# A change to a kernel

A Trainium2 kernel in raw Bass. Each change is traced through the code before it is run; then its result is given, and at the end why.

## The inputs

From the reference program:

~~~python
D_MODEL = 1024
BATCH = 1
SEQ = 256
DEPTH = 2
N_MIXERS = 2
N_RET = (DEPTH + 1) // 2
N_LRU = DEPTH // 2
RET_HEADS = D_MODEL // 256
RET_DK = 256
RET_DV = 2 * RET_DK
RET_QK_W = RET_HEADS * RET_DK
RET_V_W = RET_HEADS * RET_DV
RET_CHUNK = 128
ROPE_BASE = 10000.0
LRU_WIDTH = 1536
LRU_BLOCK = 256
LRU_BLOCKS = LRU_WIDTH // LRU_BLOCK
LRU_CONV = 4
LRU_C = 8.0
D_FF = ((8 * D_MODEL // 3 + 255) // 256) * 256
NORM_EPS = 1e-6
DEPTH_2 = 1
GRID_W = 64
CTX_LEN = 256
D_SSD = D_MODEL
SSD_HEADDIM = 64
SSD_HEADS = D_SSD // SSD_HEADDIM
SSD_GROUPS = 4
SSD_HEADS_PER_GROUP = SSD_HEADS // SSD_GROUPS
SSD_STATE = 128
CONV_W = 5
CHUNK = 128
CONV_DIM = D_SSD + 2 * SSD_GROUPS * SSD_STATE
D_FOURIER = D_MODEL // 2
FOURIER_GROUPS = 4
FOURIER_CH = D_FOURIER // FOURIER_GROUPS
D_MIX = D_SSD + D_FOURIER
D_PROJ = D_SSD + CONV_DIM + 2 * SSD_HEADS + D_FOURIER
N_EXPERT_GROUPS = 4
EXPERTS_PER_GROUP = 8
N_EXPERTS = N_EXPERT_GROUPS * EXPERTS_PER_GROUP
TOP_K_INNER = 2
def setup_inputs(seed=0):
    out = dict(first_inputs(seed))
    for name, value in second_inputs(seed + 1).items():
        if name != "x":
            out[name + "_2"] = value
    return out
def setup_inputs(seed=0):
    import zlib
    import numpy as np
    out = dict(_drawn_inputs(seed))
    spreads = {}
    factors = {'lru_gate_b': 14.461,
     'ctx_2': 4.232,
     'norm1_2': 2.885,
     'conv_b_2': 8.0,
     'd_skip_2': 200.0,
     'ssd_norm_2': 3.546,
     'b_rg_2': 21.957,
     'b_re_2': 18.345,
     'norm2_2': 3.251}
    for name, (base, spread) in spreads.items():
        noise = np.random.default_rng([zlib.crc32(name.encode()), seed]).standard_normal(out[name].shape)
        drawn = base * np.exp(spread * noise) if base else spread * noise
        out[name] = jnp.asarray(drawn.astype(out[name].dtype))
    for name, factor in factors.items():
        out[name] = (out[name] * factor).astype(out[name].dtype)
    return out
~~~

## The kernel

This version passes the check below. Parts that the changes do not touch are left out, as marked.

~~~python
from contextlib import ExitStack
import numpy as np
import concourse.bass as bass
from concourse import mybir
F32 = mybir.dt.float32
F32R = mybir.dt.float32r
I32 = mybir.dt.int32
ALU = mybir.AluOpType
ACT = mybir.ActivationFunctionType
AX_X = mybir.AxisListType.X
P = 128
T = 256
D = 1024
KD = D // P
EPS = 1e-6
HEADS, DK, DV = 4, 256, 512
KV = HEADS * DV // P
LW = 1536
KL = LW // P
# ... lines 20 to 23 left out
SH, SP_, SG_, SN = 16, 64, 4, 128
KX, KB = D // P, SG_ * SN // P
CONV = 5
CPAD = CONV // 2
ND = 2 * SH
FG = 4
NG, NJ, FE = 4, 8, 512
NE = NG * NJ
KE = FE // P
CAP = 64
UNIT = 4096
BPU = UNIT // P
BPC = 8
CHUNK = BPC * P
SPLIT = 3
RING = 6
ROT = 6
STAT, MODB = 6, 7
STRIP = 32
# ... lines 43 to 46 left out
        ("eps", 1), ("desc", NJ), ("forward", 1), ("backward", 1), ("fold", 2)]
VOFF, _n = {}, 0
for _name, _w in _VEC:
    VOFF[_name] = (_n, _w)
    _n += _w
NVEC = _n
# ... lines 53 to 60 stand in the diff
        UNIT_AT[_name, _first + _i] = _n + _i
    _n += _count
DENSE = _n
DENSE_SLOTS = 5
SLOT = [u % DENSE_SLOTS for u in range(DENSE)]
# ... lines 66 to 77 left out
CHUNK_UNIT = [(UNIT_AT[_name, _i * BPC // BPU], _i * BPC % BPU * P) for _name, (_f, _c) in CHUNK_AT.items()
# ... lines 79 to 81 left out
TILE, _seq = {}, []
def _tiles(name, n):
    _seq.extend((name, i) for i in range(n))
# ... lines 85 to 90 left out
for _kind, _h in (("s", 0), ("s", 1), ("o", 0), ("s", 2), ("o", 1), ("t", 0), ("s", 3), ("o", 2), ("t", 1), ("o", 3),
                  ("mod", 0), ("t", 2), ("t", 3)):
# ... lines 93 to 108 left out
_tiles("ffn_out1", 4)
_mod(10, 11)
TURN_LAG = 3
for _m in range(KX + KB):
    _seq.append(("ssd_in", _m))
    if _m >= TURN_LAG:
        _seq.append(("turn", _m - TURN_LAG))
_tiles("ssd_dt", 1)
for _m in range(KB):
# ... lines 118 to 143 stand in the diff
for _n, _item in enumerate(_seq):
    TILE[_item] = _n
def two_blocks(nc, a, out):
    ctx = ExitStack()
    with ctx:
        def sb(name, shape, dt=F32):
# ... lines 150 to 154 left out
        def sem(name):
            return ctx.enter_context(nc.semaphore(name))
        ps = ctx.enter_context(nc.psum_tensor("ps", [P, 8, 512], F32))
# ... lines 158 to 160 left out
        ones = sb("ones", [P, P])
# ... lines 162 to 168 left out
        mod = sb("mod", [P, 6 * KD, 2])
        coef = sb("coef", [P, 3, KD])
        csil = sb("csil", [P, KD, STRIP])
        act2 = sb("act2", [P, 2, 512])
        small = sb("small", [P, 640])
# ... lines 174 to 176 left out
        HM = sb("HM", [P, 2 * KD, T])
        SQ = sb("SQ", [P, KD, T])
        work = sb("work", [P, 13888])
        H, M = HM[:, 0:KD, :], HM[:, KD:2 * KD, :]
        flat_hm = HM[:, :, :].rearrange("p a b -> p (a b)")
        flat_sq = SQ[:, :, :].rearrange("p a b -> p (a b)")
        flat_cst = cst[:, :]
        def cut(v, *dims):
            if len(dims) == 1:
                return v
            if len(dims) == 2:
                return v.rearrange("p (a b) -> p a b", b=dims[1])
            return v.rearrange("p (a b c) -> p a b c", b=dims[1], c=dims[2])
        def at(off, *dims, of=None):
            return cut((work if of is None else of)[:, off:off + int(np.prod(dims))], *dims)
# ... lines 192 to 221 left out
        hcat = cut(flat_hm, KD, 2 * T)
        pad3 = at(0, 3, 2, T + 2 * CPAD)
        conv2 = at(1024, 2, 2, T, of=flat_sq)
        wctx = act2[:, :, 0:T]
        ctxT = at(1560, KD, T)
        xs_lat, b_lat, c_lat = at(1560, KX, T), at(3608, KB, T), at(4632, KB, T)
        xs_tok, b_tok = at(5656, 4, D), at(9752, 2, KB * P)
        mix = at(10776, KX + FG, T)
# ... lines 230 to 247 stand in the diff
        logits = at(288, 2, NG + NE)
        posP, gateP = at(7360, NE // 2 + 1, 4), at(7428, NE // 2 + 1, 4)
        msk, gw, pos1 = at(512, 2, NE), at(576, 2, NE), at(640, 2, NE)
        rt = at(704, 24, 64)
        S2, SGb, SGt = at(2240, 2, T), at(2752, 2, T), at(3264, 2, T)
# ... lines 253 to 259 left out
        bank_full = [sem(f"bank_full{i}") for i in range(ROT)]
        bank_read = [sem(f"bank_read{i}") for i in range(ROT)]
        s = {n: sem(n) for n in (
            "ld_vec", "rtok_full", "rtok_ready", "g_ready", "gate_hi", "gate_lo",  "ld_glob", "ld_ret", "ld_ssd", "ld_ctx", "ld_wdt", "ld_wfour", "ld_route",
            "ones_set", "csil_zero", "csil_ready", "w_hi_ready", "w_lo_ready", "chunk_used", "in_hi_ready", "in_lo_ready",
# ... lines 265 to 272 stand in the diff
            return ps[:, t % ROT, :]
        def await_room(pe, t):
            if t >= ROT:
                pe.wait_ge(bank_read[t % ROT], t // ROT)
        def await_full(eng, t):
            eng.wait_ge(bank_full[t % ROT], t // ROT + 1)
        def await_read(eng, t):
            eng.wait_ge(bank_read[t % ROT], t // ROT + 1)
# ... lines 281 to 300 left out
        def await_norm(eng, n):
            kind, i = NORMS[n]
            if kind == "ffn":
                await_read(eng, TILE[f"ffn_in{i}", KF - 1])
# ... lines 305 to 308 left out
            else:
                eng.wait_ge(s["h_ready"] if kind == "h" else s["x_ready"], KD * (i + 1))
        block = ctx.enter_context(nc.Block())
        @block.sync
        def _(sp):
            sp.dma_start(vec[:, :], a["vec"]).then_inc(s["ld_vec"], 16)
            for j, piece in enumerate(("x", "w", "x", "w", "x", "x", "w", "w")):
# ... lines 316 to 318 left out
                else:
                    n = (None, 0, None, 1, None, None, 2, 3)[j]
                    part = slice(n * CHUNK, (n + 1) * CHUNK)
                    sp.dma_start(ring[0][:, part], a["dense"][0][:, part]).then_inc(first_in[n], 16)
# ... lines 323 to 342 left out
            sp.wait_ge(s["route_ready"], 1)
# ... lines 344 to 351 left out
            sp.wait_ge(s["h_ready"], KD * 5)
# ... lines 353 to 355 left out
        def _(pool):
# ... lines 357 to 368 left out
            def sum_squares(i):
                for j in range(1, 4):
                    pool.wait_ge(s["sq_ready"], 4 * i + j + 1)
# ... lines 372 to 380 left out
            for j in range(KL):
                await_read(pool, TILE["lru_u", j] if j < KL // 2 else TILE["lru_y", j - KL // 2])
                v = upad[:, 2 * j:2 * j + 2, LPAD:] if j < KL // 2 else gy[:, 2 * j - KL:2 * j - KL + 2, :]
                pool.tensor_tensor(out=v, in0=v, in1=rstd2, op=ALU.mult).then_inc(s["pool_ready"], 1)
            sum_squares(3)
# ... lines 386 to 393 stand in the diff
        def _(pe):
            left = []
            def weights(name, i):
                u = UNIT_AT[name, i]
                await_unit(pe, u)
                if u:
                    left.append(slot_used[SLOT[u - 1]])
                return ring[SLOT[u]]
            def mm(o, l, r, start, stop, inc=None):
                i = pe.matmul(o, l, r, start=start, stop=stop)
                if left:
                    assert inc is None
                    i.then_inc(left.pop(), 1)
                elif inc is not None:
                    i.then_inc(inc, 1)
            def gemm(name, tile, mtiles, ktiles, src, ready=None, cols=T, per=2, first_block=0, first_tile=0):
                for m in range(mtiles):
                    t = TILE[tile, first_tile + m // per]
                    if m % per == 0:
                        await_room(pe, t)
                    for c in range(ktiles):
                        b = first_block + m * ktiles + c
                        if b % BPU == 0:
                            gemm.w = weights(name, b // BPU)
                        if m == 0 and ready is not None:
                            ready(c)
                        last = c == ktiles - 1 and (m % per == per - 1 or m == mtiles - 1)
                        mm(bank(t)[:, (m % per) * cols:(m % per + 1) * cols], gemm.w[:, (b % BPU) * P:(b % BPU + 1) * P],
                           src(c), c == 0, c == ktiles - 1, bank_full[t % ROT] if last else None)
# ... lines 423 to 433 left out
            def split_gemm(name, mtiles, ktiles, hi, lo, ready=None, tile=None, first_m=0):
                for m in range(first_m, mtiles):
                    t = TILE[tile or name, m // 2]
                    if m % 2 == 0:
                        await_room(pe, t)
# ... lines 439 to 471 left out
            def mod_rows(i):
# ... lines 473 to 478 left out
                for c in range(KD):
                    rows = slice(c % strips * STRIP, (c % strips + 1) * STRIP)
# ... lines 481 to 488 left out
            def norm_sums(squares):
                for j in range(4):
                    squares(j)
                    for c in (2 * j, 2 * j + 1):
                        mm(ps[:, STAT, 0:T], ones[:, :], SQ[:, c, :], c == 0, c == KD - 1,
                           s["stats_full"] if c == KD - 1 else None)
            def squares_of_input(i):
                return lambda j: pe.wait_ge(s["sq_ready"], 4 * i + j + 1)
# ... lines 497 to 581 left out
            for n in range(KL // 2):
# ... lines 583 to 585 left out
                for gate in range(2):
                    t = TILE["lru_gate", 2 * n + gate]
                    await_room(pe, t)
# ... lines 589 to 599 left out
            for m in range(0, KD, 2):
                await_room(pe, TILE["lru_out", m // 2])
            for n in range(3):
                w = weights("lru_out", n)
                pe.wait_ge(s["go_ready"], n + 1)
                for b in range(4 * KD):
                    c, m = (b // KD, b % KD) if n < 2 else (b % 4, b // 4)
                    t = TILE["lru_out", m // 2]
                    last = n == 2 and c == 3 and m % 2 == 1
# ... lines 609 to 620 left out
            def turn(m):
                pe.wait_ge(s["wt_ready"], m + 1)
                t = TILE["turn", m]
                await_room(pe, t)
# ... lines 625 to 628 left out
            for m in range(KX + KB):
                name, i = ("ssd_xs", m) if m < KX else ("ssd_b", m - KX)
                gemm(name, "ssd_in", 1, KD, lambda c: hcat[:, c, :],
                     (lambda c: pe.wait_ge(s["h_ready"], KD * 1 + c + 1)) if m == 0 else None, cols=2 * T, per=1,
                     first_block=i * KD, first_tile=m)
# ... lines 634 to 636 left out
            await_room(pe, t)
            pe.wait_ge(s["ld_wdt"], 16)
            for c in range(KD):
                mm(bank(t)[0:ND, :], wdt[:, c, :], hcat[:, c, :], c == 0, c == KD - 1,
                   bank_full[t % ROT] if c == KD - 1 else None)
            for m in range(KB):
                gemm("ssd_c", "ssd_in", 1, KD, lambda c: hcat[:, c, T:2 * T], per=1, first_block=m * KD,
# ... lines 644 to 651 stand in the diff
            for n, src in enumerate((a_lat[:, 0:P], a_lat[:, P:T], dtx[:, T:T + P], dtx[:, T + P:2 * T],
# ... lines 653 to 658 stand in the diff
            for g in range(SG_):
                t = TILE["state", g]
                await_room(pe, t)
                for d in range(2):
                    for tau in range(2):
# ... lines 664 to 669 stand in the diff
                    t = TILE["cb", i]
                    await_room(pe, t)
                    for j in range(2):
                        mm(bank(t)[:, j * T:(j + 1) * T], b_lat[:, i, j * P:(j + 1) * P], c_lat[:, i, :], True, True,
                           bank_full[t % ROT] if j == 1 else None)
                elif kind == "row":
                    t = TILE["row", i]
                    await_room(pe, t)
                    for d in range(2):
                        n = d * SH + i
# ... lines 680 to 728 stand in the diff
            pe.wait_ge(s["h_ready"], KD * 4)
            t = TILE["route", 0]
            for tau in range(2):
                for half in range(2):
                    tt = TILE["t_tok", 2 * tau + half]
                    await_room(pe, tt)
                    turned(tt, [H[:, 4 * half + c, tau * P:(tau + 1) * P] for c in range(4)])
            await_room(pe, t)
# ... lines 737 to 741 left out
            await_room(pe, t)
            pe.wait_ge(s["msk_ready"], 1)
# ... lines 744 to 748 left out
            for j in range(4):
                await_read(pe, TILE["t_tok", j])
            pe.wait_ge(s["route_ready"], 1)
            pe.wait_ge(s["moe_init"], 1)
            n_rounds = pe.value_load(rounds[0:1, 0:1], min_val=1, max_val=T // CAP)
            def scatter(use0, n0, par):
                for part in range(4):
                    pe.wait_ge(s["sc_free"], use0 + (n0 + max(part, 1) + 1))
# ... lines 757 to 770 left out
            with pe.Fori(0, n_rounds) as r:
                with pe.Fori(0, EXPERT_UNITS // BODY) as b:
                    turns = r * (EXPERT_UNITS // BODY) + b
                    for par in range(2):
                        pair = turns * 2 + par
                        def expert_weights(j):
                            i = EXPERT_SLOT[j]
                            pe.wait_ge(slot_full[i], turns * (16 * BODY // RING) + 16 * (DENSE_USES[i] - (i == 0) + par + 1))
                            left.append(slot_used[EXPERT_SLOT[(j - 2) % RING]])
                            return ring[i]
                        pe.wait_ge(s["xg_ready"], pair * 2 + 2)
                        for up in range(2):
                            if up:
                                pe.wait_ge(s["yp_ready"], pair + 1)
# ... lines 785 to 803 left out
                        for c in range(KE):
                            for half in range(2):
                                for e in range(2):
                                    lo = c * D + half * 512
# ... lines 808 to 814 left out
        def _(act):
            steps = [0]
            def fn(o, i, f, inc=None, **kw):
                x = act.activation(o, i, f, **kw)
                if inc is not None:
                    x.then_inc(inc, 1)
                return x
# ... lines 822 to 825 left out
            def read(t, o, f=ACT.Copy, cols=512, **kw):
                await_full(act, t)
                fn(o, bank(t)[:, 0:cols], f, bank_read[t % ROT], **kw)
            def pairs(v, j):
                return v[:, 2 * j:2 * j + 2, :].rearrange("p a b -> p (a b)")
            def squares(src, ready):
                for j in range(4):
                    ready(j)
                    fn(pairs(SQ, j), pairs(src, j), ACT.Square, s["sq_ready"])
# ... lines 835 to 955 left out
            for n in range(KL // 2):
                for gate in range(2):
                    t = TILE["lru_gate", 2 * n + gate]
                    await_full(act, t)
                    for m in range(2):
                        i = 2 * n + m
                        o = (r_tiles(i) if gate == 0 else li[:, i:i + 1, :]).rearrange("p a b -> p (a b)")
                        fn(o, bank(t)[:, m * T:(m + 1) * T], ACT.Sigmoid, bank_read[t % ROT] if m == 1 else None,
                           bias=col("lgate_b", gate * KL + i))
# ... lines 965 to 967 left out
            for n in range(3):
                for i in range(4 * n, 4 * n + 4):
                    fn(la[:, i, :], r_tiles(i)[:, 0, :], ACT.Exp, s["a_ready"] if i % 4 == 3 else None,
                       scale=nsp8[:, i:i + 1])
# ... lines 972 to 975 left out
                for i in range(4 * n, 4 * n + 4):
                    fn(r_tiles(i)[:, 0, :], r_tiles(i)[:, 0, :], ACT.Tanh, s["th_ready"] if i % 4 == 3 else None,
                       scale=sp8[:, i:i + 1])
# ... lines 979 to 998 left out
            def padded(m):
                t = TILE["ssd_in", m]
                await_full(act, t)
                if m >= 3:
                    act.wait_ge(s["conv_ready"], m - 2)
# ... lines 1004 to 1007 left out
            def silu_tile(m):
                act.wait_ge(s["conv_ready"], m + 1)
# ... lines 1010 to 1013 left out
            def turned_tile(m):
                t = TILE["turn", m]
                await_full(act, t)
# ... lines 1017 to 1027 left out
            for m in range(KB):
                padded(KX + KB + m)
                if m < TURN_LAG:
                    turned_tile(KX + KB - TURN_LAG + m)
                silu_tile(KX + KB + m - 1)
            silu_tile(KX + 2 * KB - 1)
            act.wait_ge(s["dt_dve"], 1)
            fn(dtb, dtb, ACT.Exp, s["dt_act"], scale=-1.0)
# ... lines 1036 to 1078 stand in the diff
            for tau in range(2):
                for half in range(2):
                    read(TILE["t_tok", 2 * tau + half], t_tok[:, tau, half * 512:(half + 1) * 512])
            act.wait_ge(s["exp_arg"], 1)
            fn(rt[:, 1, 0:8], rt[:, 0, 0:8], ACT.Exp, s["exp_ready"])
            act.wait_ge(s["exp_arg"], 2)
            fn(rt[:, 14, 0:2], rt[:, 13, 0:2], ACT.Exp, s["exp_ready"])
            act.wait_ge(s["route_ready"], 1)
# ... lines 1087 to 1093 left out
            with act.Fori(0, n_rounds) as r:
                with act.Fori(0, EXPERT_UNITS // BODY) as b:
                    for par in range(2):
                        pair = r * (NE // 2) + b * 2 + par
                        act.wait_ge(s["gu_full"], pair * 2 + 1)
                        fn(gs, ps[:, 0, :], ACT.Silu, s["gs_ready"])
                        act.wait_ge(s["ht_full"], pair + 1)
                        fn(hT[:, :, :].rearrange("p a b -> p (a b)"), ps[:, 0, :], ACT.Copy, s["ht_ready"])
                        gathered(pair + 2)
                        act.wait_ge(s["y_full"], pair + 1)
# ... lines 1104 to 1107 left out
        def _(dve):
# ... lines 1109 to 1113 left out
            def tt(o, x, y, op, inc=None):
                i = dve.tensor_tensor(out=o, in0=x, in1=y, op=op)
                if inc is not None:
                    i.then_inc(inc, 1)
                return i
            def ts(o, x, s1, op0, s2=None, op1=None, inc=None):
                i = dve.tensor_scalar(o, x, s1, s2, op0, op1) if op1 is not None else dve.tensor_scalar(o, x, s1, None, op0)
                if inc is not None:
                    i.then_inc(inc, 1)
                return i
            def stt(o, x, sc, y, op0, op1, inc=None):
                i = dve.scalar_tensor_tensor(out=o, in0=x, scalar=sc, in1=y, op0=op0, op1=op1)
                if inc is not None:
                    i.then_inc(inc, 1)
                return i
            MUL, ADD, SUB, MAX, EQ = ALU.mult, ALU.add, ALU.subtract, ALU.max, ALU.is_equal
# ... lines 1130 to 1139 left out
            def weights_lo(upto):
                for n in range(chunk[0], upto):
                    u, lo = CHUNK_UNIT[n]
# ... lines 1143 to 1318 left out
            dve.wait_ge(s["mod_full"], 12)
# ... lines 1320 to 1329 left out
            def conv(m):
                lo = 0 if m < KX + KB else 1
                await_read(dve, TILE["ssd_in", m])
# ... lines 1333 to 1345 left out
            await_full(dve, t)
# ... lines 1347 to 1349 left out
            await_read(dve, t)
            dve.wait_ge(s["wt_ready"], KX + 2 * KB)
            stt(dtb, dtx, -1.0, dtx, MUL, MAX, s["dt_dve"])
            dve.wait_ge(s["dt_act"], 2)
            ts(dtc, dtb, 1.0, ADD, inc=s["dt_dve"])
            dve.wait_ge(s["dt_act"], 3)
# ... lines 1356 to 1359 left out
            for half in range(2):
                lo, hi = half * T, half * T + T
                dst = dtc[:, 0:T] if half == 0 else a_lat[:, :]
                fw = dtc[:, T:2 * T]
# ... lines 1364 to 1369 left out
            ts(dtc[:, 0:T], dtc[:, 0:T], stot, SUB, -1.0, MUL, inc=s["dt_dve"])
            dve.wait_ge(s["dt_act"], 4)
            tt(dtx[:, 0:T], dtc[:, 0:T], scr[:, 0:T], MUL)
            ts(dtx[:, T:2 * T], scr[:, T:2 * T], 1.0, MUL, inc=s["dt_ready"])
            t = TILE["dt_tok", 0]
# ... lines 1375 to 1388 stand in the diff
                yx = xs_lat[:, pair, :]
                stt(yx, yx, col("d_skip", pair), bank(t)[:, 0:T], MUL, ADD, bank_read[t % ROT])
                await_read(dve, t)
                if pair == 0:
# ... lines 1393 to 1433 stand in the diff
                t = TILE["mix_out", j]
                await_full(dve, t)
                for m in range(2):
                    c = 2 * j + m
                    stt(X[:, c, :], bank(t)[:, m * T:(m + 1) * T], mod[:, 2 * KD + c, 0:1], X[:, c, :], MUL, ADD,
# ... lines 1439 to 1445 left out
            await_full(dve, t)
            bias = col("b_route", 0, NG + NE).unsqueeze(1).to_broadcast([P, 2, NG + NE])
            tt(logits[:, :, :], cut(bank(t)[:, 0:128], 2, 64)[:, :, 0:NG + NE], bias, ADD, bank_read[t % ROT])
            await_read(dve, t)
# ... lines 1450 to 1485 left out
            dve.wait_ge(s["exp_ready"], 2)
# ... lines 1487 to 1514 left out
            dve.tensor_copy(rounds[:, 0:1], rt[:, 22, 1:2]).then_inc(s["route_ready"], 1)
            dve.wait_ge(s["route_ready"], 1)
# ... lines 1517 to 1519 left out
            def scatter_add(use0, n0):
                for part in range(4):
                    dve.wait_ge(s["sc_full"], use0 + (n0 + part + 1))
# ... lines 1523 to 1531 left out
            with dve.Fori(0, n_rounds) as r:
                with dve.Fori(0, EXPERT_UNITS // BODY) as b:
                    turns = r * (EXPERT_UNITS // BODY) + b
                    for par in range(2):
                        pair = turns * 2 + par
                        select(b * 8 + 4 * par + 4, 1 - par, pair + 2)
                        scatter_add(turns * 10, 5 * par)
                        dve.wait_ge(s["gs_ready"], pair + 1)
                        dve.wait_ge(s["gu_full"], pair * 2 + 2)
                        tt(hs, gs, ps[:, 1, :], MUL, s["hs_ready"])
                        dve.wait_ge(s["sc_full"], turns * 10 + (5 * par + 5))
                        dve.tensor_copy(SGt[:, par, :], ps[:, 6 + (5 * par + 4) % 2, 0:T]).then_inc(s["sc_free"], 1)
                dve.wait_ge(s["sel_ready"], (r + 1) * (NE // 2) + 1)
                ts(posP.rearrange("p a b -> p (a b)"), posP.rearrange("p a b -> p (a b)"), float(CAP), SUB,
                   inc=s["moe_init"])
                dve.wait_ge(s["moe_init"], r + 2)
# ... lines 1548 to 1553 left out
def _units(x):
    n = -(-x.shape[1] // UNIT)
    if n * UNIT != x.shape[1]:
        x = np.concatenate([x, np.zeros((P, n * UNIT - x.shape[1]), x.dtype)], 1)
    return x.reshape(P, n, UNIT).transpose(1, 0, 2)
def _blocks(w, tiles=None):
    kt, mt = w.shape[0] // P, w.shape[1] // P
    x = w.reshape(kt, P, mt, P).transpose(1, 2, 0, 3)
    if tiles is not None:
        x = x[:, tiles]
    return _units(x.reshape(P, -1))
def _outer_blocks(w, tiles=None):
    kt, mt = w.shape[0] // P, w.shape[1] // P
    x = w.reshape(kt, P, mt, P).transpose(1, 2, 0, 3)
    if tiles is not None:
# ... lines 1569 to 1574 stand in the diff
    return np.moveaxis(x.reshape(*x.shape[:-1], -1, P), -1, 0).reshape(P, -1)
def _constants():
    f = np.float32
    tok = np.arange(T)
    inv = (f(1.0) / (f(10000.0) ** (np.arange(DK // 2, dtype=f) / f(DK // 2)))).astype(f)
# ... lines 1580 to 1588 left out
    ssd = np.zeros((P, 2048), f)
    ch = 2 * np.pi * (np.outer(np.arange(P), np.arange(P)) % P) / P
    ssd[:, 0:P], ssd[:, P:256] = np.cos(ch), np.sin(ch)
    ln = 2 * np.pi * (np.outer(tok, tok) % T) / T
    norm = (T * P) ** -0.5
# ... lines 1594 to 1605 stand in the diff
def _layout(i):
    one = {n: np.asarray(x) for n, x in i.items()}
    wr = one["ret_w_in"][0]
    lo = 2 * HEADS * DK
    hv = HEADS * DV
# ... lines 1611 to 1616 left out
    wi = one["w_in_2"][0]
    z0, x0 = 0, D
# ... lines 1619 to 1621 left out
    f0 = t0 + ND
    parts = {
        "mod": np.concatenate([_units(_rows(one["w_mod_2"][0][:, i * 512:(i + 1) * 512]).reshape(P, -1)) for i in range(MODS)]),
        "ret_q": _blocks(wr[:, 0:D]), "ret_k": _blocks(wr[:, D:lo]), "ret_g": _outer_blocks(wr[:, lo + hv:]),
        "ret_v": np.concatenate([_units(_rows(wr[:, lo + h * DV:lo + (h + 1) * DV]).reshape(P, -1)) for h in range(HEADS)]),
        "ret_out": _blocks(one["ret_w_out"][0]),
# ... lines 1628 to 1634 stand in the diff
        parts[f"ffn_out{layer}"] = _blocks(one["ffn_w_out"][layer])
    dense = np.concatenate([parts[name][first:first + n] for name, first, n in STREAM])
    experts = []
    for e in range(0, NE, 2):
        for name in ("w_eg_2", "w_eu_2", "w_ed_2"):
            experts += [_units(_rows(one[name][0, x]).reshape(P, -1)) for x in (e, e + 1)]
    vec = np.zeros((P, NVEC), np.float32)
    def put(name, x, rows=P):
        off, n = VOFF[name]
# ... lines 1644 to 1683 left out
~~~

## The check

Each version is built for the chip and then run in the instruction-level simulator with its race detector on. The run must end, and the outputs must be finite and agree with the reference within bounds. A version can fail by a data race, a semaphore race, a deadlock, NaN or inf, wrong values, a read of memory that it has not written, or a refusal by the build. The simulator fills memory that was never written with NaN and refuses most reads of bytes that still belong to an earlier tile. The race detector takes semaphore waits and drains, with what follows from them, as order. Queue order serves between TensorE's matmuls and transposes, except in the row-tile case below; on another engine it does not order a compute instruction's write after an earlier compute instruction's read, whatever the distance. It also counts as data races, when nothing orders them, two engines on one PSUM bank and 32-partition quadrant, reads included; two matmuls from different row tiles of one tiling mode into one bank and quadrant; and two Pool instructions in which different Q7 cores both read or both write the same 16 partitions, the cores being counted from each operand's start partition. A wait on an engine's compute instruction covers its earlier compute instructions. Most reads of SBUF or PSUM bytes last written under another tensor's name are refused, padding included.

## Change 1, to the kernel above

~~~diff
--- before.py
+++ after.py
@@ -53,8 +53,8 @@
 STREAM = [("ret_g", 0, 4), ("ret_v", 0, 4), ("ret_q", 0, 2), ("ret_k", 0, 2), ("mod", 0, 1), ("ret_out", 0, 4),
           ("mod", 1, 2), ("ffn_in0", 0, 11), ("ffn_out0", 0, 6), ("mod", 3, 2), ("lru_u", 0, 3), ("lru_y", 0, 3),
           ("lru_gate", 0, 2), ("mod", 5, 3), ("lru_out", 0, 3), ("mod", 8, 2), ("ffn_in1", 0, 11),
-          ("ffn_out1", 0, 6), ("mod", 10, 2), ("ssd_xs", 0, 2), ("ssd_b", 0, 1), ("ssd_c", 0, 1), ("ssd_z", 0, 2),
-          ("ssd_f", 0, 1), ("mix_out", 0, 3)]
+          ("ffn_out1", 0, 6), ("mod", 10, 2), ("ssd_xs", 0, 2), ("ssd_b", 0, 1), ("ssd_c", 0, 1), ("ssd_f", 0, 1),
+          ("ssd_z", 0, 2), ("mix_out", 0, 3)]
 UNIT_AT, _n = {}, 0
 for _name, _first, _count in STREAM:
     for _i in range(_count):
@@ -118,26 +118,24 @@
     _seq.append(("ssd_in", KX + KB + _m))
     if _m < TURN_LAG:
         _seq.append(("turn", KX + KB - TURN_LAG + _m))
-_tiles("ssd_z", 4)
 _tiles("ssd_f", 2)
-_tiles("dt_tok", 1)
+for _item in (("ssd_z", 0), ("dft", 0), ("dft", 3), ("ssd_z", 1), ("dt_tok", 0), ("dft", 1), ("dft", 4), ("dft", 6), ("dft", 9),
+              ("ssd_z", 2), ("dft", 2), ("dft", 5), ("dft", 7), ("dft", 10), ("ssd_z", 3), ("dft", 8), ("dft", 11)):
+    _seq.append(_item)
 _tiles("state", SG_)
 def head_order():
     yield "cb", 0
     yield "row", 0
     yield "row", 1
-    for h in range(SH):
-        if h + 2 < SH:
-            if (h + 2) % 4 == 0:
-                yield "cb", (h + 2) // 4
-            yield "row", h + 2
-        yield "y", h
+    for pair in range(SH // 2):
+        if pair + 1 < SH // 2:
+            if pair % 2:
+                yield "cb", (pair + 1) // 2
+            yield "row", 2 * pair + 2
+            yield "row", 2 * pair + 3
+        yield "y", pair
 for _kind, _i in head_order():
-    if _kind != "y":
-        _seq.append((_kind, _i))
-    elif _i % 2 == 0:
-        _seq.append(("y", _i // 2))
-_tiles("dft", 3 * FG)
+    _seq.append((_kind, _i))
 _tiles("mix_out", 4)
 _tiles("t_tok", 4)
 _tiles("route", 2)
@@ -230,18 +228,20 @@
         h0 = at(0, SG_, 512, of=flat_sq)
         dtx, dta, dtb, dtc = (flat_sq[0:ND, 512 * i:512 * i + 512] for i in range(4))
         scr = flat_cst[0:ND, 2048:2560]
-        wfour = at(2048, FG, P, of=flat_cst)
+        wfour = act2[:, :, T:2 * T]
+        spec = at(2048, 2, T, of=flat_cst)
         elog, sneg, stot = small[0:ND, 161:162], small[0:ND, 160:161], small[0:ND, 162:163]
         tok6 = at(256, 6, ND, of=small)
-        nega = at(448, 2, ND, of=small)
         xw = cut(flat_hm, 4, D)
-        rmask, decm = at(0, 2, 2, 384, of=flat_hm), at(1536, 2, 2, 384, of=flat_hm)
-        ce = at(3072, 2, 512, of=flat_hm)
-        cbx = at(0, 2, 384)
+        decm = at(0, 4, 768, of=flat_hm)
+        ce_at = [at(3072 + 512 * i, 512, of=flat_hm) for i in range(2)] + [at(512 * i, 512, of=flat_cst) for i in range(2)]
+        xf, xb = xs_tok[:, 0:2, :], xs_tok[:, 2:4, :]
+        cbx = at(0, 2, 2, 384)
+        ysq = [at(9752, 512), at(10264, 512), at(2048, 512, of=flat_cst), at(0, 512, of=flat_sq)]
         ccs = cst[:, 0:256]
         clx, slx = at(256, 2, T, of=flat_cst), at(768, 2, T, of=flat_cst)
         smask = at(1280, 2, 384, of=flat_cst)
-        zz, spec = at(0, 2, 512, of=flat_hm), at(1024, 2, T, of=flat_hm)
+        zz = at(0, 2, 512)
         t_tok = cut(flat_hm[:, KD * T:2 * KD * T], 2, D)
         macc = SQ
         wroute = at(0, KD, NG + NE)
@@ -265,8 +265,8 @@
             "sq_ready", "osq_ready", "sum_ready", "silu_ready", "hid_ready", "gy_ready", "pool_ready", "pool_step", "stats_full", "rstd_ready", "scaled_ready", "h_ready", "x_ready", "rope_done",
             "on_ready", "omv_ready", "osd_ready", "pads_zero", "uc_ready", "lsp_dve", "lsp_act", "a_ready",
             "th_ready", "lsq_arg", "lsq_ready", "go_ready", "mod_full", "mod_ready", "conv_ready", "wt_ready",
-            "dt_dve", "dt_act", "dt_ready", "tok6_ready", "xw_ready", "ea_ready", "dec_ready",
-            "m_ready", "even_head", "y_ready", "exp_arg", "exp_ready", "msk_ready", "route_ready", "moe_init",
+            "dt_dve", "dt_act", "dt_ready", "xw_ready", "xd_ready", "rl_ready", "ce_ready", "dec_ready",
+            "m_ready", "y_ready", "exp_arg", "exp_ready", "msk_ready", "route_ready", "moe_init",
             "eq_ready", "sel_ready", "gath_full", "xg_ready", "sc_full", "sc_free", "gu_full", "gs_ready",
             "hs_ready", "ht_full", "ht_ready", "y_full", "yp_ready", "out_done", "dve_step", "act_step")}
         def bank(t):
@@ -386,8 +386,8 @@
             await_read(pool, TILE["ffn_out1", 3])
             pool.dma_start(cst[:, 0:2048], a["ssd_cst"]).then_inc(s["ld_ssd"], 16)
             pool.dma_start(ctxT, a["ctx"]).then_inc(s["ld_ctx"], 16)
-            pool.wait_ge(s["tok6_ready"], 1)
-            pool.dma_start(wfour, a["wfour"]).then_inc(s["ld_wfour"], 16)
+            pool.wait_ge(s["mod_full"], 12)
+            pool.dma_start(wfour, a["wfour"].rearrange("p (a b) n -> p a (b n)", a=2)).then_inc(s["ld_wfour"], 16)
             pool.wait_ge(s["y_ready"], KX)
             pool.dma_start(wroute, a["wroute"]).then_inc(s["ld_route"], 16)
         @block.tensor
@@ -644,8 +644,37 @@
                      first_tile=KX + KB + m)
                 if m < TURN_LAG:
                     turn(KX + KB - TURN_LAG + m)
-            gemm("ssd_z", "ssd_z", KX, KD, lambda c: hcat[:, c, T:2 * T])
+            def dft_in(g):
+                t = TILE["dft", 3 * g]
+                await_room(pe, t)
+                if g == 0:
+                    await_read(pe, TILE["ssd_f", 1])
+                for tau in range(2):
+                    mm(bank(t)[:, tau * 256:(tau + 1) * 256], mix[:, KX + g, tau * P:(tau + 1) * P], ccs, True, True,
+                       bank_full[t % ROT] if tau == 1 else None)
+            def dft_tokens(g):
+                t = TILE["dft", 3 * g + 1]
+                await_room(pe, t)
+                await_read(pe, TILE["dft", 3 * g])
+                for n, (tau, part, tab) in enumerate(((0, 0, clx), (1, 0, clx), (0, 1, slx), (1, 1, slx))):
+                    lo = tau * 256 + part * P
+                    mm(bank(t)[:, 0:T], zz[:, g % 2, lo:lo + P], tab[:, tau, :], n == 0, n == 3,
+                       bank_full[t % ROT] if n == 3 else None)
+            def dft_out(g):
+                t = TILE["dft", 3 * g + 2]
+                await_room(pe, t)
+                await_read(pe, TILE["dft", 3 * g + 1])
+                mm(bank(t)[:, 0:T], wfour[:, g // 2, g % 2 * P:(g % 2 + 1) * P], spec[:, g % 2, :], True, True,
+                   bank_full[t % ROT])
+            def gate_tile(j):
+                gemm("ssd_z", "ssd_z", 2, KD, lambda c: hcat[:, c, T:2 * T], first_block=2 * j * KD, first_tile=j)
             gemm("ssd_f", "ssd_f", FG, KD, lambda c: hcat[:, c, T:2 * T])
+            pe.wait_ge(s["ld_ssd"], 16)
+            pe.wait_ge(s["conv_ready"], KX + 2 * KB)
+            gate_tile(0)
+            dft_in(0)
+            dft_in(1)
+            gate_tile(1)
             t = TILE["dt_tok", 0]
             await_room(pe, t)
             pe.wait_ge(s["dt_ready"], 1)
@@ -653,6 +682,19 @@
                                      dtx[:, 0:P], dtx[:, P:T])):
                 i = pe.transpose(bank(t)[:, n * ND:(n + 1) * ND], src, ident[0:ND, 0:ND])
             i.then_inc(bank_full[t % ROT], 1)
+            dft_tokens(0)
+            dft_tokens(1)
+            dft_in(2)
+            dft_in(3)
+            gate_tile(2)
+            pe.wait_ge(s["ld_wfour"], 16)
+            dft_out(0)
+            dft_out(1)
+            dft_tokens(2)
+            dft_tokens(3)
+            gate_tile(3)
+            dft_out(2)
+            dft_out(3)
             pe.wait_ge(s["xw_ready"], 4)
             await_read(pe, TILE["turn", KX + KB - 1])
             await_read(pe, TILE["turn", KX + KB - 2])
@@ -664,6 +706,11 @@
                         mm(bank(t)[:, d * 256:(d + 1) * 256], b_tok[:, tau, g * P:(g + 1) * P],
                            xw[:, 2 * d + tau, g * 256:(g + 1) * 256], tau == 0, tau == 1,
                            bank_full[t % ROT] if d == 1 and tau == 1 else None)
+            def y_sums(j):
+                pe.wait_ge(s["sq_ready"], 4 * 6 + j + 1)
+                for c in range(2):
+                    mm(ps[:, STAT, 0:T], ones[:, :], ysq[j][:, c * T:(c + 1) * T], j == 0 and c == 0, j == 3 and c == 1,
+                       s["stats_full"] if j == 3 and c == 1 else None)
             pe.wait_ge(s["wt_ready"], KX + 2 * KB)
             for kind, i in head_order():
                 if kind == "cb":
@@ -680,49 +727,46 @@
                         mm(bank(t)[:, d * T:(d + 1) * T], ident[0:ND, n:n + 1].to_broadcast([ND, P]), a_lat[:, :], True,
                            True, bank_full[t % ROT] if d == 1 else None)
                 else:
-                    t = TILE["y", i // 2]
-                    if i % 2 == 0:
-                        await_room(pe, t)
+                    t = TILE["y", i]
+                    await_room(pe, t)
                     if i == 0:
+                        pe.wait_ge(s["xd_ready"], 4)
                         await_read(pe, TILE["state", 2])
                         await_read(pe, TILE["state", 3])
-                    pe.wait_ge(s["m_ready"], i + 1)
-                    rows = slice((i % 2) * SP_, (i % 2 + 1) * SP_)
-                    xh = [xs_tok[:, 2 + j, i * SP_:(i + 1) * SP_] for j in range(2)]
-                    dm, par = decm[:, i % 2], i % 2
-                    state_of = h0[:, i // 4, :]
-                    lo = (i % 4) * SP_
-                    mm(bank(t)[rows, 0:T], xh[0], dm[:, 0, 0:T], True, False)
-                    mm(bank(t)[rows, 0:P], xh[0], dm[:, 0, T:T + P], False, False)
-                    mm(bank(t)[rows, P:T], xh[1], dm[:, 1, 0:P], False, False)
-                    mm(bank(t)[rows, 0:T], xh[1], dm[:, 1, P:P + T], False, False)
-                    mm(bank(t)[rows, 0:T], state_of[:, lo:lo + SP_], ce[:, par, 0:T], False, False)
-                    mm(bank(t)[rows, 0:T], state_of[:, 256 + lo:256 + lo + SP_], ce[:, par, T:2 * T], False, True,
-                       bank_full[t % ROT] if i % 2 == 1 else s["even_head"])
-            def fourier(g):
-                t = TILE["dft", 3 * g]
-                await_room(pe, t)
-                if g == 0:
-                    await_read(pe, TILE["ssd_f", 1])
-                    pe.wait_ge(s["ld_wfour"], 16)
-                for tau in range(2):
-                    mm(bank(t)[:, tau * 256:(tau + 1) * 256], mix[:, KX + g, tau * P:(tau + 1) * P], ccs, True, True,
-                       bank_full[t % ROT] if tau == 1 else None)
-                await_room(pe, t + 1)
-                await_read(pe, t)
-                for n, (tau, part, tab) in enumerate(((0, 0, clx), (1, 0, clx), (0, 1, slx), (1, 1, slx))):
-                    lo = tau * 256 + part * P
-                    mm(bank(t + 1)[:, 0:T], zz[:, g % 2, lo:lo + P], tab[:, tau, :], n == 0, n == 3,
-                       bank_full[(t + 1) % ROT] if n == 3 else None)
-                await_room(pe, t + 2)
-                await_read(pe, t + 1)
-                mm(bank(t + 2)[:, 0:T], wfour[:, g, :], spec[:, g % 2, :], True, True, bank_full[(t + 2) % ROT])
-            fourier(0)
-            norm_sums(squares_of_input(6))
-            for g in range(1, FG):
-                fourier(g)
-            gemm("mix_out", "mix_out", KD, KX + FG, lambda c: mix[:, c, :],
-                 lambda c: pe.wait_ge(s["h_ready"], KD * 2 + c + 1) if c < KX else await_read(pe, TILE["dft", 3 * (c - KX) + 2]))
+                    pe.wait_ge(s["m_ready"], 2 * i + 2)
+                    for part in range(6):
+                        for h in (2 * i, 2 * i + 1):
+                            rows, lo = slice(h % 2 * SP_, (h % 2 + 1) * SP_), h % 4 * SP_
+                            head = slice(h * SP_, (h + 1) * SP_)
+                            dm, state_of = decm[:, h % 4, :], h0[:, h // 4, :]
+                            x, cols, y = (
+                                (xf[:, 0, head], slice(0, T), dm[:, 0:T]),
+                                (xb[:, 0, head], slice(0, P), dm[:, T:T + P]),
+                                (xf[:, 1, head], slice(P, T), dm[:, 384:384 + P]),
+                                (xb[:, 1, head], slice(0, T), dm[:, 384 + P:768]),
+                                (state_of[:, lo:lo + SP_], slice(0, T), ce_at[h % 4][:, 0:T]),
+                                (state_of[:, 256 + lo:256 + lo + SP_], slice(0, T), ce_at[h % 4][:, T:2 * T]))[part]
+                            mm(bank(t)[rows, cols], x, y, part == 0, part == 5,
+                               bank_full[t % ROT] if part == 5 and h % 2 else None)
+                    if i % 2 == 0 and i:
+                        y_sums(i // 2 - 1)
+            for j in range(4):
+                await_room(pe, TILE["mix_out", j])
+            for b in range(KD * (KX + FG)):
+                c, m = (KX + b // KD, b % KD) if b < KD * FG else ((b - KD * FG) % KX, (b - KD * FG) // KX)
+                t = TILE["mix_out", m // 2]
+                if b % BPU == 0:
+                    w = weights("mix_out", b // BPU)
+                if b == KD * FG:
+                    y_sums(3)
+                if m == 0:
+                    if c < KX:
+                        pe.wait_ge(s["h_ready"], KD * 2 + c + 1)
+                    else:
+                        await_read(pe, TILE["dft", 3 * (c - KX) + 2])
+                last = c == KX - 1 and m % 2 == 1
+                mm(bank(t)[:, m % 2 * T:(m % 2 + 1) * T], w[:, b % BPU * P:(b % BPU + 1) * P], mix[:, c, :],
+                   c == KX and m % 2 == 0, last, bank_full[t % ROT] if last else None)
             left.append(slot_used[SLOT[DENSE - 1]])
             norm_sums(squares_of_input(7))
             pe.wait_ge(s["ld_route"], 16)
@@ -1036,43 +1080,62 @@
             fn(elog, col("a_log", rows=ND), ACT.Exp, s["dt_act"])
             act.wait_ge(s["dt_dve"], 2)
             fn(dta, dtc, ACT.Ln, s["dt_act"])
+            for j in range(2):
+                read(TILE["ssd_f", j], pairs(mix, 4 + j))
             act.wait_ge(s["dt_dve"], 3)
             fn(dtc[:, 0:T], dtc[:, 0:T], ACT.Exp, s["dt_act"])
-            for j in range(4):
+            def gate_tile(j):
                 read(TILE["ssd_z", j], pairs(mix, j), ACT.Silu)
-            for j in range(2):
-                read(TILE["ssd_f", j], pairs(mix, 4 + j))
+            def y_square(j):
+                act.wait_ge(s["y_ready"], 2 * j + 2)
+                fn(ysq[j], pairs(xs_lat, j), ACT.Square, s["sq_ready"])
+            def dft_in(g):
+                read(TILE["dft", 3 * g], zz[:, g % 2, :])
+            def dft_tokens(g):
+                read(TILE["dft", 3 * g + 1], spec[:, g % 2, :], cols=T)
+            def dft_out(g):
+                read(TILE["dft", 3 * g + 2], mix[:, KX + g, :], cols=T)
+            act.wait_ge(s["conv_ready"], KX + 2 * KB)
+            gate_tile(0)
+            dft_in(0)
+            dft_in(1)
+            gate_tile(1)
+            act.wait_ge(s["dt_ready"], 1)
+            dft_tokens(0)
+            dft_tokens(1)
+            dft_in(2)
+            dft_in(3)
+            gate_tile(2)
+            dft_out(0)
+            dft_out(1)
+            dft_tokens(2)
+            dft_tokens(3)
+            gate_tile(3)
+            dft_out(2)
+            dft_out(3)
             for g in range(SG_):
                 read(TILE["state", g], h0[:, g, :])
-            act.wait_ge(s["tok6_ready"], 1)
+            await_read(act, TILE["dt_tok", 0])
             for h in range(SH):
                 t = TILE["row", h]
                 await_full(act, t)
-                if h >= 2:
-                    act.wait_ge(s["m_ready"], h - 1)
-                fn(act2[:, h % 2, :], bank(t), ACT.Exp, s["ea_ready"])
-                await_read(act, t)
-                if h >= 2:
-                    if h % 2 == 0:
-                        act.wait_ge(s["even_head"], h // 2)
-                    else:
-                        await_full(act, TILE["y", (h - 2) // 2])
-                dm, rm = decm[:, h % 2], rmask[:, h % 2]
+                if h >= 4:
+                    await_full(act, TILE["y", h // 2 - 2])
+                dm = decm[:, h % 4, :]
                 for j in range(2):
                     mid = T - j * P
-                    fn(dm[:, j, 0:mid], rm[:, j, 0:mid], ACT.Exp, bias=nega[:, j, h:h + 1])
-                    fn(dm[:, j, mid:384], rm[:, j, mid:384], ACT.Exp, s["dec_ready"] if j == 1 else None,
-                       bias=nega[:, j, SH + h:SH + h + 1])
-            squares(xs_lat, lambda j: act.wait_ge(s["y_ready"], KX))
-            def fourier(g):
-                t = TILE["dft", 3 * g]
-                read(t, zz[:, g % 2, :])
-                read(t + 1, spec[:, g % 2, :], cols=T)
-                read(t + 2, mix[:, KX + g, :], cols=T)
-            fourier(0)
+                    fn(dm[:, j * 384:j * 384 + mid], bank(t)[:, j * P:T], ACT.Relu, scale=-1.0, bias=tok6[:, j, h:h + 1])
+                    fn(dm[:, j * 384 + mid:(j + 1) * 384], bank(t)[:, T:T + (j + 1) * P], ACT.Relu, s["rl_ready"] if j else None,
+                       scale=-1.0, bias=tok6[:, j, SH + h:SH + h + 1])
+                if h >= 2:
+                    act.wait_ge(s["ce_ready"], h - 1)
+                fn(act2[:, h % 2, :], bank(t), ACT.Exp, bank_read[t % ROT])
+                act.wait_ge(s["rl_ready"], h + 1)
+                fn(dm, dm, ACT.Exp, s["dec_ready"], scale=-1.0)
+                if h >= 6 and h % 4 == 2:
+                    y_square(h // 4 - 1)
+            y_square(3)
             inv_rms(10)
-            for g in range(1, FG):
-                fourier(g)
             squares(X, lambda j: await_read(act, TILE["mix_out", j]))
             inv_rms(11)
             modulated(2, lambda c: H[:, c, :], lambda c: coef[:, 2, c:c + 1], lambda c: mod[:, 3 * KD + c, 0:1])
@@ -1375,14 +1438,18 @@
             await_full(dve, t)
             dve.tensor_copy(tok6[:, :, :].rearrange("p a b -> p (a b)"), bank(t)[:, 0:6 * ND]).then_inc(bank_read[t % ROT], 1)
             await_read(dve, t)
-            ts(nega[:, :, :], tok6[:, 0:2, :], -1.0, MUL, inc=s["tok6_ready"])
             for m in range(KX):
                 await_read(dve, TILE["turn", m])
-            await_full(dve, TILE["ssd_f", 1])
+            await_full(dve, TILE["ssd_z", 3])
             for d in range(2):
                 for tau in range(2):
                     w16 = tok6[:, 4 + tau, d * SH:(d + 1) * SH].unsqueeze(2).to_broadcast([P, SH, SP_])
                     tt(cut(xw[:, 2 * d + tau, :], SH, SP_), cut(xs_tok[:, tau, :], SH, SP_), w16, MUL, s["xw_ready"])
+            dve.wait_ge(s["xw_ready"], 4)
+            for d, x in ((0, xf), (1, xb)):
+                for tau in range(2):
+                    w16 = tok6[:, 2 + tau, d * SH:(d + 1) * SH].unsqueeze(2).to_broadcast([P, SH, SP_])
+                    tt(cut(x[:, tau, :], SH, SP_), cut(xb[:, tau, :], SH, SP_), w16, MUL, s["xd_ready"])
             def y_out(pair):
                 t = TILE["y", pair]
                 await_full(dve, t)
@@ -1393,41 +1460,38 @@
                     for j in range(4):
                         await_read(dve, TILE["ssd_z", j])
                 tt(yx, yx, mix[:, pair, :], MUL, s["y_ready"])
-            dve.wait_ge(s["ld_ssd"], 16)
+            def masked(g):
+                t = TILE["cb", g]
+                await_full(dve, t)
+                if g >= 2:
+                    dve.wait_ge(s["m_ready"], 4 * (g - 1))
+                bk, o = bank(t), cbx[:, g % 2]
+                tt(o[:, 0, 0:T], bk[:, 0:T], smask[:, 0, 0:T], MUL)
+                tt(o[:, 0, T:384], bk[:, 0:P], smask[:, 0, T:384], MUL)
+                tt(o[:, 1, 0:P], bk[:, T + P:2 * T], smask[:, 1, 0:P], MUL)
+                tt(o[:, 1, P:384], bk[:, T:2 * T], smask[:, 1, P:384], MUL, bank_read[t % ROT])
+            def from_state(h):
+                await_read(dve, TILE["row", h])
+                if h >= 4:
+                    await_full(dve, TILE["y", h // 2 - 2])
+                cg = c_lat[:, h // 4:h // 4 + 1, :].to_broadcast([P, 2, T])
+                tt(cut(ce_at[h % 4], 2, T), cut(act2[:, h % 2, :], 2, T), cg, MUL, s["ce_ready"])
             await_full(dve, TILE["state", SG_ - 1])
+            masked(0)
+            from_state(0)
             for h in range(SH):
+                if h + 1 < SH:
+                    if (h + 1) % 4 == 0:
+                        masked((h + 1) // 4)
+                    from_state(h + 1)
                 if h % 4 == 0:
-                    t = TILE["cb", h // 4]
-                    await_full(dve, t)
-                    if h:
-                        dve.wait_ge(s["m_ready"], h)
-                    bk = bank(t)
-                    dve.tensor_copy(cbx[:, 0, 0:T], bk[:, 0:T])
-                    dve.tensor_copy(cbx[:, 0, T:384], bk[:, 0:P])
-                    dve.tensor_copy(cbx[:, 1, 0:P], bk[:, T + P:2 * T])
-                    dve.tensor_copy(cbx[:, 1, P:384], bk[:, T:2 * T]).then_inc(bank_read[t % ROT], 1)
-                    await_read(dve, t)
-                t = TILE["row", h]
-                dve.wait_ge(s["ea_ready"], h + 1)
-                for j in range(2):
-                    tt(rmask[:, h % 2, j, :], bank(t)[:, j * P:j * P + 384], smask[:, j, :], ADD,
-                       bank_read[t % ROT] if j == 1 else None)
-                cg = c_lat[:, h // 4:h // 4 + 1, :].to_broadcast([P, 2, T])
-                if h >= 2:
-                    if h % 2 == 0:
-                        dve.wait_ge(s["even_head"], h // 2)
-                    else:
-                        await_full(dve, TILE["y", (h - 2) // 2])
-                tt(cut(ce[:, h % 2, :], 2, T), cut(act2[:, h % 2, :], 2, T), cg, MUL)
+                    await_read(dve, TILE["cb", h // 4])
                 dve.wait_ge(s["dec_ready"], h + 1)
-                dm = decm[:, h % 2]
-                for j in range(2):
-                    mid = T - j * P
-                    stt(dm[:, j, 0:mid], dm[:, j, 0:mid], tok6[:, 2 + j, h:h + 1], cbx[:, j, 0:mid], MUL, MUL)
-                    stt(dm[:, j, mid:384], dm[:, j, mid:384], tok6[:, 2 + j, SH + h:SH + h + 1], cbx[:, j, mid:384], MUL,
-                        MUL, s["m_ready"] if j == 1 else None)
-                if h % 2 == 0 and h >= 2:
-                    y_out(h // 2 - 1)
+                dm = decm[:, h % 4, :]
+                tt(dm, dm, cbx[:, h // 4 % 2].rearrange("p a b -> p (a b)"), MUL, s["m_ready"])
+                if h % 2 == 0 and h >= 4:
+                    y_out(h // 2 - 2)
+            y_out(KX - 2)
             y_out(KX - 1)
             normed(10, lambda c: xs_lat[:, c, :], lambda c: mix[:, c, :], lambda c: col("ssd_norm", c))
             for j in range(4):
@@ -1569,6 +1633,10 @@
         x = x[:, tiles]
     first = x[:, :BPC].transpose(0, 2, 1, 3)
     return _units(np.concatenate([first.reshape(P, -1), x[:, BPC:].reshape(P, -1)], 1))
+def _mix_blocks(w):
+    kt, mt = w.shape[0] // P, w.shape[1] // P
+    x = w.reshape(kt, P, mt, P).transpose(1, 0, 2, 3)
+    return _units(np.concatenate([x[:, KX:].reshape(P, -1), x[:, :KX].transpose(0, 2, 1, 3).reshape(P, -1)], 1))
 def _rows(w):
     return w.reshape(-1, P, w.shape[1]).transpose(1, 0, 2)
 def _cols(x):
@@ -1594,12 +1662,11 @@
     for tau in range(2):
         ssd[:, 256 + T * tau:256 + T * (tau + 1)] = np.cos(ln[tau * P:(tau + 1) * P]) * norm
         ssd[:, 768 + T * tau:768 + T * (tau + 1)] = -np.sin(ln[tau * P:(tau + 1) * P]) * norm
-    off = f(-1.0e30)
     for j in range(2):
         kk = np.arange(P)[:, None] + j * P
         fw, bw = (tok[None, :] if j == 0 else tok[None, P:]), (tok[None, :P] if j == 0 else tok[None, :])
         ssd[:, 1280 + 384 * j:1664 + 384 * j] = np.concatenate(
-            [np.where(fw >= kk, f(0), off), np.where(bw <= kk, f(0), off)], 1)
+            [np.where(fw >= kk, f(1), f(0)), np.where(bw <= kk, f(1), f(0))], 1)
     glob = np.concatenate([np.tile(np.arange(CAP, dtype=f), (P, 1)), np.eye(P, dtype=f),
                            np.triu(np.ones((P, P), f), 1)], 1)
     return ret, ssd, glob
@@ -1628,7 +1695,7 @@
         "lru_y": _blocks(one["lru_w_in"][0][:, 0:LW]), "lru_u": _outer_blocks(one["lru_w_in"][0][:, LW:]),
         "lru_gate": np.concatenate(gate_units), "lru_out": _units(_rows(one["lru_w_out"][0]).reshape(P, -1)),
         "ssd_xs": _blocks(wi[:, x0:b0]), "ssd_b": _blocks(wi[:, b0:c0]), "ssd_c": _blocks(wi[:, c0:t0]),
-        "ssd_z": _blocks(wi[:, z0:x0]), "ssd_f": _blocks(wi[:, f0:]), "mix_out": _blocks(one["w_out_2"][0]),
+        "ssd_z": _blocks(wi[:, z0:x0]), "ssd_f": _blocks(wi[:, f0:]), "mix_out": _mix_blocks(one["w_out_2"][0]),
     }
     for layer in range(2):
         parts[f"ffn_in{layer}"] = _outer_blocks(one["ffn_w_in"][layer], ffn_order)
~~~

### Trace

1. Diff in order.
 - STREAM: ssd_f unit before ssd_z.
 - `_seq`: dft tiles interleaved with ssd_z and dt_tok; y by pair.
 - Views: wfour in act2[T:2T], spec in cst 2048:2560, decm HM 0:3072, four ce slots, xf/xb in xs_tok, cbx at work 0:1536, ysq, zz at work 0.
 - Semaphores: tok6_ready, ea_ready and even_head go; xd_ready, rl_ready and ce_ready come.
 - Pool: wfour DMA waits mod_full 12.
 - TensorE: dft helpers, gate_tile, y_sums, paired y, k-outer mix_out.
 - ScalarE: Relu then Exp for the decay, y_square.
 - VectorE: xd products, masked, from_state, one product per head.
 - Host: 0/1 mask, `_mix_blocks`.

2. Units. ssd_f has 4*8 = 32 blocks, one unit; ssd_z has 64, two units. `first_block=2*j*KD` gives 0, 16, 32, 48, so `weights` runs at j = 0 and j = 2; j = 1 and 3 reuse gemm.w, and the dft code between uses `mm` without touching it. The order f, z0, z1 matches STREAM. Each pending `left` lands on a c == 0 matmul with inc None. Closed.

3. Does the tile order match the queues? `_seq` gives f0 f1 z0 d0 d3 z1 dt d1 d4 d6 d9 z2 d2 d5 d7 d10 z3 d8 d11. TensorE issues gate0, in0, in1, gate1, dt, tokens0/1, in2/3, gate2, out0/1, tokens2/3, gate3, out2/3: the same. ScalarE reads in that order except dt, which VectorE reads. Tile d2 is six after dt and waits for VectorE's read, which depends only on earlier work. Closed.

4. spec shares cst 2048:2560 with scr. VectorE's last scr read carries `s["dt_ready"]`, and ScalarE has `act.wait_ge(s["dt_ready"], 1)` before dft_tokens(0). For spec[0] reused at g = 2, the full tile d7 follows dft_out(0) on TensorE. zz overlaps pad3; `act.wait_ge(s["conv_ready"], KX + 2 * KB)` stands before it. zz[0] at g = 2 follows dft_tokens(0) through TensorE order. Closed.

5. wfour in act2: wctx ends at column T, so the halves are disjoint. The Exp into act2 of row 0 waits for a row tile issued after dft_out(3). Whether a left-out line uses act2[T:2T] late cannot be seen; mod_full 12 follows the ffn_out1 matmuls, which need the hidden data. No fault printed.

6. xw and its new neighbours on VectorE. xw covers all of HM, hcat too; `await_full(dve, TILE["ssd_z", 3])` follows ssd_f and every z matmul. Next, `dve.wait_ge(s["xw_ready"], 4)` orders the xw reads of xs_tok[:, 0:2] before xf overwrites those bytes. That wait exists only for a VectorE read followed by a VectorE write.

7. The xd loop is `for d, x in ((0, xf), (1, xb)):` with `tt(cut(x[:, tau, :], SH, SP_), cut(xb[:, tau, :], SH, SP_), w16, MUL, s["xd_ready"])`. By hand:
 - trip 1 (d 0, tau 0): reads xb[0] = work 7704:8728, writes xf[0] = 5656:6680.
 - trip 2 (d 0, tau 1): reads xb[1] = 8728:9752, writes xf[1].
 - trip 3 (d 1, tau 0): reads and writes 7704:8728.
 - trip 4 (d 1, tau 1): reads and writes 8728:9752.
 Is trip 1's read ordered before trip 3's write? `tt` only attaches an increment. The only consumer of xd_ready is TensorE's `pe.wait_ge(s["xd_ready"], 4)`. No wait or drain stands on VectorE between trips 1 and 4. The check's rule is that queue order outside TensorE does not order a write after an earlier read, whatever the distance. In-place use within trip 3 is harmless, but trip 1 against trip 3, and trip 2 against trip 4, are separate instructions on the same bytes. This is unordered on every schedule.

8. Could another engine's handshake close it? The trips follow one another with no await between; an increment alone makes no order without a wait. The old code guarded the same kind of reuse of cbx with `dve.wait_ge(s["m_ready"], h)`, as the new `masked` does with `4 * (g - 1)`. The gap in the xd loop stands.

9. Decay path. decm[h % 4] is rewritten at h >= 4 after y tile h//2-2 is full: h = 4 waits y0, h = 15 waits y5 (heads 10, 11). rl_ready h+1 stands between Relu and Exp. act2[h % 2] is rewritten after ce_ready h-1, that is head h-2. ce slot 2 covers ccs and the first half of clx, written after row 2 is read, long after the dft matmuls. cbx half g%2 waits for m_ready 4(g-1); g = 2 waits 4, the heads of group 0. Closed.

10. Banks in the head loop: cb0 r0 r1 r2 r3 y0 cb1 r4 r5 y1 r6 r7. r7 is six after y0 and needs y_out(0), done at h = 4, which needs only row 5. No cycle. In y, even and odd heads write rows 0:64 and 64:128 of one bank: separate quadrants, each with its own start.

11. mix_out: for each bank only c == KX with even m starts; the odd half finds clear bits and overwrites, as the Trainium skill's PSUM page allows for groups on disjoint columns of a bank. At b = 32 `weights` leaves an entry, then y_sums(3) issues its first matmul with inc None, so the assertion holds. `_mix_blocks` puts k = 8..11 first, k-outer, then m-outer over k = 0..7, matching the index formula.

12. ysq: slots 0 and 1 reuse b_tok after the states, slot 2 reuses spec after dft_out(3), slot 3 reuses h0[0] after y7. The later squares into SQ wait for mix_out reads, after y_sums(3). Closed.

13. Ranking: arithmetic, rotation and layout hold in the printed lines. The certain fault is the write of xb in trips 3 and 4 after the reads in trips 1 and 2 with no VectorE wait. The forecast is a data race reported on xs_tok.

Verdict before the run: it fails with a data race (chance of passing: 8 in 100).

### Result

The version deadlocked.

~~~text
DeadlockException: Deadlock detected!
simulate(): machine quiescent with 38 timeline(s) still parked — deadlock:
  Core 0: ACT waits for DVE, DVE waits for ACT.
  The program has branches, so an instruction said to be still to come may never run.
  Core 0: ACT is stuck at I-9059 (Activation, kernel.py:862): y_ready (Sem192) is 1 and must be >= 2. DVE I-10800 (TensorTensor, kernel.py:1178) would add 1, but comes 4 instructi
~~~

## Trying a fix

ACT is parked in `y_square(0)`, called at h = 6: `y_ready` is 1 and 2 is needed. The missing increment is DVE's `y_out(1)`, at its own h = 6. Before it, that trip calls `from_state(7)`, whose `await_read(dve, TILE["row", 7])` needs ACT's Exp of row 7, which follows the parked wait. The printed message is cut after "comes 4 instructi". The added line `if h >= 6 and h % 4 == 2:` closes this cycle, and would again at h = 10 and 14. The square must follow the Exp of rows 7, 11 and 15, so it moves one head later; DVE's prefetch stays. Separately, step 7's unwaited writes of `xb` after trips 1 and 2 read it remain; a wait for `xd_ready` 2 orders them.

~~~diff
--- before.py
+++ after.py
@@ -1133,5 +1133,5 @@
                 act.wait_ge(s["rl_ready"], h + 1)
                 fn(dm, dm, ACT.Exp, s["dec_ready"], scale=-1.0)
-                if h >= 6 and h % 4 == 2:
+                if h >= 7 and h % 4 == 3:
                     y_square(h // 4 - 1)
             y_square(3)
@@ -1448,4 +1448,6 @@
             dve.wait_ge(s["xw_ready"], 4)
             for d, x in ((0, xf), (1, xb)):
+                if d:
+                    dve.wait_ge(s["xd_ready"], 2)
                 for tau in range(2):
                     w16 = tok6[:, 2 + tau, d * SH:(d + 1) * SH].unsqueeze(2).to_broadcast([P, SH, SP_])
~~~

At h = 7, 11 and 15 ACT has read the row that `from_state` wants, so `y_out(1)`, `y_out(3)` and `y_out(5)` can run. TensorE parks in `y_sums` only after issuing rows 7, 11 and 15, while DVE needs the next `cb` only later. The `xd_ready` wait reads a count that trips 1 and 2 supply. The remaining risk is a race or wrong values after the old stopping point, or in left-out uses of `act2`. Chance of passing: 73 in 100.

The patched version passed the check.

The pass confirms that a Square placed after the Exp of rows 7, 11 and 15 ends the deadlock; the patched version was not run on a chip. That hunk cures the fault and gives up one head of lead for the Square. The `xd_ready` wait is more order than any run showed to be needed. Calling `y_out` ahead of `from_state(h + 1)` would also break the cycle by hand (not run).

## Why change 1 failed

The deciding rule comes from the code: each engine's stream is in order, so a wait cannot be met by an increment that stands behind work the waiting engine issues later. Before the change, ScalarE squared `xs_lat` only after its head loop, with `act.wait_ge(s["y_ready"], KX)`. A chip would hang too (not run); the Trainium skill's page on debugging hangs names unsatisfiable semaphore waits as a cause.

The trace in hindsight. Step 10 concluded "No cycle" after checking only bank room. No step walked the wait in `y_square`; step 12 looked at the bytes of `ysq` alone. Setting ScalarE's h = 6 trip beside VectorE's, with `from_state(h + 1)` ahead of `y_out(h // 2 - 2)`, shows it.

Steps 7, 8 and 13 made the `xd_ready` loop the certain fault. The first run went through that loop and reported only the deadlock. The patched version has a wait there, so its pass does not show whether the race detector would have objected without it. The printed loop does read `xb` in trip 1 and write it in trip 3 with no wait between, so the doubt was sound under the check's stated rule, but "certain" went beyond what the runs bear out.

On a chip, the Trainium skill's VectorE page says that the next op does not start until the pipeline empties, though it adds that an op that is not held starts earlier. One whole trip lies between each read and the write of its bytes, which makes a clash unlikely, though no chip run shows it.

To carry over. When a change puts a wait on a consumer's progress inside a loop whose other engine works one trip ahead, write out both engines' streams for the first trip that waits. Check that the awaited increment does not stand behind something the waiting engine issues only after that wait, in the same trip or a later one.
